# A change to a kernel

A Trainium2 kernel in raw Bass. Each change is traced through the code before it is run; then its result is given, and at the end why.

## The inputs

From the reference program:

~~~python
D_MODEL = 2048
BATCH = 1
SEQ = 256
DEPTH = 2
CHUNK = 64
QBLOCK = 128
N_A_LAYERS = DEPTH // 2
N_B_LAYERS = DEPTH - N_A_LAYERS
EXPAND = 2
W_A = EXPAND * D_MODEL
POOL_WINDOWS = (2, 4, 8, 16)
N_POOL_GROUPS = len(POOL_WINDOWS)
G_A = W_A // N_POOL_GROUPS
N_HEADS = 16
QK_NOPE = 128
QK_ROPE = 64
QK_HEAD = QK_NOPE + QK_ROPE
V_HEAD = 128
KV_LORA = 512
Q_LORA = 512
W_B = N_HEADS * V_HEAD
ROPE_THETA = 10000.0
EPS = 1e-6
DEPTH_2 = 1
HEAD_DIM = 64
A_HEADS = 16
A_KV_HEADS = 2
WINDOW = 128
BLOCK = 128
B_HEADS = 16
KV_RANK = 256
IDX_HEADS = 16
IDX_DIM = 64
TOPK_MAX = 256
NUM_BUCKETS = 32
MAX_DISTANCE = 128
D_FF = 5632
CONV_WIDTH = 3
NEG_INF = -1e30
IDX_SCALE = IDX_DIM ** -0.5 * IDX_HEADS ** -0.5
MIX_WIDTH = (A_HEADS + B_HEADS) * HEAD_DIM
A_Q = A_HEADS * HEAD_DIM
A_KV = A_KV_HEADS * HEAD_DIM
B_Q = B_HEADS * HEAD_DIM
I_Q = IDX_HEADS * IDX_DIM
IN_WIDTH = A_Q + 2 * A_KV + B_Q + KV_RANK + I_Q + IDX_DIM + IDX_HEADS
_drawn_inputs = setup_inputs
def setup_inputs(seed=0):
    out = dict(first_inputs(seed))
    for name, value in second_inputs(seed + 1).items():
        if name != "x":
            out[name + "_2"] = value
    return out
def setup_inputs(seed=0):
    import zlib
    import numpy as np
    out = dict(_drawn_inputs(seed))
    spreads = {}
    factors = {'a_norm_g': 3.294,
     'a_scale': 4.562,
     'kv_norm_g': 8.0,
     'kv_latent_g': 8.0,
     'k_norm_g': 8.0,
     'b_norm_g': 8.0,
     'b_q_latent_g': 8.0,
     'b_q_norm_g': 8.0,
     'norm_attn_2': 17.196,
     'attn_sinks_2': 64.0,
     'kv_norm_2': 64.0,
     'norm_ffn_2': 33.792,
     'conv_b_2': 62.104,
     'norm_final_2': 7.812,
     'b_mod_2': 3.54,
     'rel_bias_2': 8.0}
    for name, (base, spread) in spreads.items():
        noise = np.random.default_rng([zlib.crc32(name.encode()), seed]).standard_normal(out[name].shape)
        drawn = base * np.exp(spread * noise) if base else spread * noise
        out[name] = __import__('jax').numpy.asarray(drawn.astype(out[name].dtype))
    for name, factor in factors.items():
        out[name] = (out[name] * factor).astype(out[name].dtype)
    return out
~~~

## The kernel

This version passes the check below. Parts that the changes do not touch are left out, as marked.

~~~python
from contextlib import ExitStack, contextmanager
import numpy as np
import concourse.bass as bass
from concourse import mybir
F32 = mybir.dt.float32
F32R = mybir.dt.float32r
I32 = mybir.dt.int32
ALU = mybir.AluOpType
ACT = mybir.ActivationFunctionType
AX = mybir.AxisListType
P = 128
TOK = 256
HALVES = TOK // P
D = 2048
KD = D // P
# ... lines 16 to 23 left out
NOPE, ROPE, VD, LORA = 128, 64, 128, 512
# ... lines 25 to 42 left out
RING = 4
AHEAD = 3
SLAB_K = 2
SLAB_N = 512
SLAB = SLAB_K * SLAB_N
SC = P + TOK
V_A_NORM, V_A_SCALE, V_KV_NORM, V_KV_LAT, V_B_NORM, V_Q_LAT = 0, 16, 48, 64, 68, 84
# ... lines 50 to 52 left out
TWO_PI_A = 6.28125
TWO_PI_B = float(np.float32(np.round((2 * np.pi - TWO_PI_A) * 2 ** 21) / 2 ** 21))
TWO_PI_C = float(2 * np.pi - TWO_PI_A - TWO_PI_B)
ROUND = 1.5 * 2 ** 23
PI_CLAMP = 3.1415925
def constants():
# ... lines 59 to 72 left out
    parts["inv_freq"] = np.tile(np.float32(10000.0) ** (-np.arange(0, ROPE, 2, dtype=np.float32) / np.float32(ROPE)), 4)[:, None]
# ... lines 74 to 86 left out
    return np.ascontiguousarray(np.concatenate([a.astype(np.float32) for a in parts.values()], 1)), cols
class Count:
    def __init__(self):
        self.base, self.k, self.i, self.per = 0, 0, None, 0
    def enter(self, i, per):
        self.i, self.per, self.base, self.k = i, per, self.base + self.k, 0
    def leave(self, n):
        assert self.k == self.per, (self.k, self.per)
        self.base, self.k, self.i = self.base + n * self.per, 0, None
    def step(self, n=1):
        self.k += n
    def value(self, add=0):
        v = self.base + self.k + add
        return v if self.i is None else self.i * self.per + v
    def total(self):
        assert self.i is None
        return self.base + self.k
    def slot(self, ring):
        assert self.i is None or self.per % ring == 0
        return (self.base + self.k) % ring
    def turn(self, ring, add=0):
        v = (self.base + self.k) // ring + add
        return v if self.i is None else self.i * (self.per // ring) + v
# ... lines 110 to 117 left out
def two_block_kernel(nc, t, out, cols):
    fixed = ExitStack()
    with fixed:
        def sb(name, shape, dt=F32, scope=fixed):
            return scope.enter_context(nc.sbuf_tensor(name, shape, dt))
        def sem(name):
            return fixed.enter_context(nc.semaphore(name))
        xT = sb("xT", [P, KD, TOK])
        h_hi = sb("h_hi", [P, KD, TOK], F32R)
        h_lo = sb("h_lo", [P, KD, TOK], F32R)
# ... lines 128 to 130 left out
        tmp = [sb(f"tmp{s}", [P, 4, TOK]) for s in range(2)]
# ... lines 132 to 136 left out
        rms_inv = sb("rms_inv", [P, TOK])
# ... lines 138 to 144 left out
        cos = sb("cos", [P, TOK])
        sin = sb("sin", [P, TOK])
        def tab(name, a=0, b=None, rows=P):
            lo, hi = cols[name]
            return table[0:rows, lo + a:(hi if b is None else lo + b)]
        acc = [fixed.enter_context(nc.psum_tensor(f"acc{s}", [P, 4, TOK], F32)) for s in range(2)]
        sums = fixed.enter_context(nc.psum_tensor("sums", [P, 2, 512], F32))
        side = fixed.enter_context(nc.psum_tensor("side", [P, 2, 512], F32))
        rms_sum, lat_sum = sums[:, 0, 0:TOK], sums[:, 1, 0:TOK]
# ... lines 154 to 169 left out
        with ExitStack() as scope:
            hk_hi = sb("hk_hi", [P, KD, TOK], F32R, scope)
            hk_lo = sb("hk_lo", [P, KD, TOK], F32R, scope)
        with ExitStack() as scope:
            c_hi = sb("c_hi", [P, 4, TOK], F32R, scope)
            c_lo = sb("c_lo", [P, 4, TOK], F32R, scope)
            q_hi = sb("q_hi", [P, 4, TOK], F32R, scope)
            q_lo = sb("q_lo", [P, 4, TOK], F32R, scope)
            gate_b = sb("gate_b", [P, HEADS, TOK], F32, scope)
            kr_raw = sb("kr_raw", [P, TOK], F32, scope)
            kr_swap = sb("kr_swap", [P, TOK], F32, scope)
            kr_rot = sb("kr_rot", [P, TOK], F32, scope)
            kr_sq = sb("kr_sq", [ROPE, TOK], F32, scope)
            kq = [sb(f"kq{s}", [P, 4, TOK], F32, scope) for s in range(2)]
            qr = [sb(f"qr{s}", [P, TOK], F32, scope) for s in range(2)]
            vs = [sb(f"vs{s}", [P, HALVES, 2 * VD], F32, scope) for s in range(2)]
# ... lines 186 to 192 left out
            m_probT = sb("m_probT", [P, 2, SC], F32, scope)
            m_out = sb("m_out", [P, 2, TOK], F32, scope)
            m_max = sb("m_max", [P, 2, 2], F32, scope)
            m_neg = sb("m_neg", [P, 2, 2], F32, scope)
            m_sum = sb("m_sum", [P, 2, 2], F32, scope)
            m_inv = sb("m_inv", [P, 2, 2], F32, scope)
            pos = sb("pos", [P, TOK], I32, scope)
            angle = kq[1]
        mod_scope.close()
        with ExitStack() as scope:
            proj = sb("proj", [P, PROJ, TOK], F32, scope)
            bias = sb("bias", [P, HEADS, TOK], F32, scope)
            kiwi = sb("kiwi", [KW, TOK], F32, scope)
            ki_dup = sb("ki_dup", [P, TOK], F32, scope)
            ka_dup = sb("ka_dup", [P, 2, TOK], F32, scope)
# ... lines 208 to 233 left out
        raw_landed = [sem(f"raw_landed{s}") for s in range(RING)]
        hi_ready = sem("hi_ready")
        lo_ready = sem("lo_ready")
        slab_used = sem("slab_used")
        acc_taken = [sem(f"acc_taken{s}") for s in range(2)]
        ident_in, table_in, vec_in, x_in, rel_in, pos_in, bias_in, bias_out, sinks_in = map(sem, (
            "ident_in", "table_in", "vec_in", "x_in", "rel_in", "pos_in", "bias_in", "bias_out", "sinks_in"))
# ... lines 241 to 248 stand in the diff
        mod_landed = [sem(f"mod_landed{s}") for s in range(2)]
        lat_sq, lat_stat, lat_std, lat_norm, lat_hi_ready, lat_lo_ready = map(sem, (
            "lat_sq", "lat_stat", "lat_std", "lat_norm", "lat_hi_ready", "lat_lo_ready"))
        angle_ready, trig_ready, kr_ready, kr_done = map(sem, ("angle_ready", "trig_ready", "kr_ready", "kr_done"))
        m_ksq, m_sq, m_swapped, m_folded, gate_ready, m_stat, m_std, m_recip, m_diag_ready, m_spread, m_kinv_ready, m_qk, m_score, m_max_ready, m_exp, m_prob_ready, \
            m_turned, m_turned_in, m_pv, m_out_ready, m_mix_hi, mix_lo = map(sem, (
                "m_ksq", "m_sq", "m_swapped", "m_folded", "gate_ready", "m_stat", "m_std", "m_recip", "m_diag_ready", "m_spread", "m_kinv_ready", "m_qk", "m_score", "m_max_ready",
                "m_exp", "m_prob_ready", "m_turned", "m_turned_in", "m_pv", "m_out_ready", "m_mix_hi", "mix_lo"))
        side_done, side_taken, bias_ready = map(sem, ("side_done", "side_taken", "bias_ready"))
        idx_dots, idx_relu, idx_added = map(sem, ("idx_dots", "idx_relu", "idx_added"))
        att = []
        for kind in ("win", "sel"):
            att.append({n: sem(f"{kind}_{n}") for n in (
                "score", "max", "exp", "inv", "prob", "turned", "turned_in", "pv", "mix_hi", "mix_lo")})
        conv_silu_ready, f_hi_ready, f_lo_ready = map(sem, ("conv_silu_ready", "f_hi_ready", "f_lo_ready"))
        fin_ready, fin_turned = sem("fin_ready"), sem("fin_turned")
        y_stored = [sem(f"y_stored{s}") for s in range(2)]
        y_copied = sem("y_copied")
        dve_step = sem("dve_step")
        mod_started = sem("mod_started")
        mod_step = sem("mod_step")
# ... lines 270 to 281 left out
        def _(sp):
# ... lines 283 to 289 left out
            def stream(w, rows, row0, col0, n=SLAB_N):
                for r in range(0, rows, SLAB_K * P):
                    load(w[bass.ds(row0 + r, SLAB_K * P), bass.ds(col0, n)], SLAB_K, n)
# ... lines 293 to 300 left out
            for row, swapped, g in ((V_KR, V_KRS, t["k_norm_g"]), (V_QR, V_QRS, t["b_q_norm_g"][0])):
                for rep in range(2):
                    sp.dma_start(rows[0][row:row + 1, rep * ROPE:(rep + 1) * ROPE], g[NOPE:QK].unsqueeze(0)).then_inc(vec_in, 16)
                    for half in range(2):
                        lo = rep * ROPE + half * (ROPE // 2)
                        frm = NOPE + (1 - half) * (ROPE // 2)
                        sp.dma_start(rows[0][swapped:swapped + 1, lo:lo + ROPE // 2],
                                     g[frm:frm + ROPE // 2].unsqueeze(0)).then_inc(vec_in, 16)
# ... lines 309 to 311 left out
            with loop(sp, GROUPS, [(slabs, 56)]) as g:
                for half in range(2):
                    stream(a_in, D, 0, g * G_A + half * SLAB_N)
                for half in range(2):
                    stream(a_in, D, 0, g * G_A + (W_A + half * SLAB_N))
                for half in range(2):
                    stream(a_group, G_A, g * G_A, half * SLAB_N)
# ... lines 319 to 326 stand in the diff
            def pair(p):
                stream(t["kv_w_b"], LORA, 0, p * 512)
                stream(t["b_w_q_b"][0], LORA, 0, p * 384, 384)
            with loop(sp, PAIRS // 2, [(slabs, 8)]) as i:
                pair(i * 2)
                pair(i * 2 + 1)
            for w in (t["b_w_out"][0],):
                with loop(sp, 2, [(slabs, 16)]) as i:
                    for m in range(2):
                        stream(w, D, 0, i * 1024 + m * SLAB_N)
            w_in = t["w_in_2"][0]
            with loop(sp, 3, [(slabs, 16)]) as i:
                for m in range(2):
                    stream(w_in, D, 0, i * 1024 + m * SLAB_N)
            stream(w_in, D, 0, 6 * SLAB_N)
# ... lines 342 to 374 left out
        def _(gp):
            gp.wait_ge(csilu_ready, 1)
# ... lines 377 to 382 left out
            with loop(gp, 6, [(slabs, 2 * KD), (steps, 4 * KD - 2)]) as v:
                mod_load(v, 0)
                mod_load(v, 1)
                gp.wait_ge(mod_ready, v + 1)
                for j in range(2 * KD):
                    s, k = j % 2, j // 2
                    a = mod_acc[:, s * 1024:(s + 1) * 1024]
                    gp.wait_ge(mod_landed[s], slabs.turn(2, 1) * 16)
                    gp.sem_inc(mod_started, 1)
                    slabs.step()
                    if k == 0:
                        gp.tensor_scalar(a, mod_raw[s][:, :], silu_c[:, 0:1], 1.0, ALU.mult, ALU.mult).then_inc(mod_step, 1)
                        steps.step()
                    else:
                        gp.tensor_scalar(mod_raw[s][:, :], mod_raw[s][:, :], silu_c[:, k:k + 1], 1.0, ALU.mult, ALU.mult)\
                            .then_inc(mod_step, 1)
                        steps.step()
                        gp.wait_ge(mod_step, steps.value())
                        gp.tensor_tensor(a, a, mod_raw[s][:, :], ALU.add).then_inc(mod_step, 1)
                        steps.step()
# ... lines 403 to 408 stand in the diff
                                 tab(kind).unsqueeze(1).broadcast_to([P, HEADS, TOK]), ALU.add).then_inc(bias_ready, 1)
            def scale(kind):
                for p in range(TILES):
                    gp.wait_ge(att[kind]["inv"], p + 1)
                    pr, inv = prob[p % AHEAD], a_inv[p % AHEAD]
                    for half, (lo, hi) in enumerate(((0, P), (P, SC))):
                        for e in range(2):
                            last = gp.tensor_scalar(pr[:, e, lo:hi], pr[:, e, lo:hi], inv[:, half, e:e + 1], 1.0, ALU.mult, ALU.mult)
                    last.then_inc(att[kind]["prob"], 1)
            bias_mask("window_mask", 0)
# ... lines 419 to 424 stand in the diff
            def split(n):
                for _ in range(n):
                    s = slabs.slot(RING)
                    act.wait_ge(raw_landed[s], slabs.turn(RING, 1) * 16)
                    act.wait_ge(slab_used, slabs.value(1))
                    act.activation(w_hi[s][:, :], raw[s][:, :], ACT.Copy).then_inc(hi_ready, 1)
                    slabs.step()
            def split_queries(n):
                for _ in range(n):
                    s = slabs.slot(RING)
                    act.wait_ge(raw_landed[s], slabs.turn(RING, 1) * 16)
# ... lines 436 to 440 left out
            def product(n):
                done.step(n)
                act.wait_ge(slab_used, done.value(RING))
                s = macros.slot(2)
                return s
            def taken(ins):
                ins.then_inc(acc_taken[macros.slot(2)], 1)
                macros.step()
            vec_src = [
                (0, V_A_NORM, 16, t["a_norm_g"][0]), (0, V_A_SCALE, 32, t["a_scale"][0]), (0, V_KV_NORM, 16, t["kv_norm_g"]),
                (0, V_KV_LAT, 4, t["kv_latent_g"]), (0, V_B_NORM, 16, t["b_norm_g"][0]), (0, V_Q_LAT, 4, t["b_q_latent_g"][0]),
# ... lines 452 to 457 left out
            act.dma_start(pos[:, :], t["positions"][0:1, :].broadcast_to([P, TOK])).then_inc(pos_in, 16)
            def square(m, buffers=tmp):
                if m >= 2:
                    act.wait_ge(sq_summed, groups.value(-1))
                act.activation(buffers[m % 2][:, :, :], xT[:, 4 * m:4 * m + 4, :], ACT.Square).then_inc(sq_ready, 1)
                groups.step()
# ... lines 464 to 482 stand in the diff
                    norms.step()
                    act.wait_ge(norm_ready, norms.value())
                    x = tmp[j // 2 % 2][:, j % 2 * 2:j % 2 * 2 + 2, :]
                    if shift is None:
                        last = act.activation(hi[:, 2 * j:2 * j + 2, :], x, ACT.Copy)
                    else:
                        for n in range(2):
# ... lines 490 to 496 stand in the diff
            pools = Count()
            with loop(act, GROUPS, [(slabs, 56), (done, 56), (macros, 10), (pools, 2)]) as g:
                def pooled_hi(q):
                    pools.step()
                    act.wait_ge(pool_ready, pools.value())
                    act.activation(pool_hi[:, 4 * q:4 * q + 4, :], tmp[q][:, :, :], ACT.Copy).then_inc(pool_hi_ready, 1)
                def y_split(q):
                    act.wait_ge(acc_taken[macros.slot(2)], macros.turn(2, 2))
                    macros.step()
                    act.activation(y_hi[:, 4 * q:4 * q + 4, :], tmp[q][:, :, :], ACT.Copy).then_inc(y_hi_ready, 1)
                done.step(16)
# ... lines 508 to 513 left out
                for q in range(2):
                    s = product(8)
# ... lines 516 to 527 left out
            def latent(a, b):
                after_taken()
                act.activation(b[:, :, :], a[:, :, :], ACT.Square).then_inc(lat_sq, 1)
                lats.step()
            def latent_split(a, hi, k):
                act.wait_ge(lat_stat, lats.value())
                act.activation(rms_std[:, :], lat_sum, ACT.Sqrt, bias=eps[:, :], scale=1.0 / (k * P)).then_inc(lat_std, 1)
                act.wait_ge(lat_norm, lats.value())
                act.activation(hi[:, :, :], a[:, 0:k, :], ACT.Copy).then_inc(lat_hi_ready, 1)
            def swap_halves(o, x):
                for n in range(2):
                    to, x0 = n * ROPE, x[n]
# ... lines 540 to 542 left out
            h_split(hi=hk_hi)
            split(4)
            for m in range(2):
                square(m, kq)
            h_split()
# ... lines 548 to 565 stand in the diff
                if m == 3:
                    split_queries(2)
                done.step(8)
                after_taken()
                act.activation(gate_b[:, 4 * m:4 * m + 4, :], tmp[m % 2][:, :, :], ACT.Silu).then_inc(gate_ready, 1)
                if m == 1:
                    act.wait_ge(angle_ready, 1)
                    act.activation(sin[:, :], angle[:, 0, :], ACT.Sin)
                    act.activation(cos[:, :], angle[:, 1, :], ACT.Sin).then_inc(trig_ready, 1)
            def bias_store(n):
                h = slice(n * HEADS // 2, (n + 1) * HEADS // 2)
                act.dma_start(bias_lines[h, :, :], lines[h, :].unsqueeze(1).broadcast_to([HEADS // 2, P, SC])).then_inc(bias_out, 16)
            act.wait_ge(line_ready, 1)
            bias_store(0)
            pairs = Count()
            def m_stage_k(slot):
                s = product(2)
                macros.step()
                act.wait_ge(m_pv, pairs.value(1))
                act.activation(vs[slot][:, :, :], acc[s][:, 2:4, :], ACT.Copy)
                act.activation(tmp[0][:, 0:2, :], acc[s][:, 0:2, :], ACT.Square).then_inc(m_ksq, 1)
            def m_stage_q():
                s = product(2)
                macros.step()
                act.activation(tmp[0][:, 2:4, :], acc[s][:, 0:2, :], ACT.Square)
                act.activation(qr_sq[:, :], acc[s][:, 2, :], ACT.Square).then_inc(m_sq, 1)
                return s
            def m_swap(s):
                act.wait_ge(m_qk, pairs.value(1))
                swap_halves(qr_swap, (acc[s][0:ROPE, 2, :], acc[s][ROPE:P, 2, :])).then_inc(m_swapped, 1)
# ... lines 596 to 611 left out
            def m_hi(p):
                outs.step()
                act.wait_ge(m_out_ready, outs.value())
                act.activation(h_hi[:, bass.ds(p * 2, 2), :], m_out[:, :, :], ACT.Copy).then_inc(m_mix_hi, 1)
# ... lines 616 to 675 left out
            act.activation(tmp[0][:, 0:2, :], proj[:, T_C:T_C + 2, :], ACT.Square).then_inc(lat_sq, 1)
# ... lines 677 to 686 left out
            def attention(kind):
                sm = att[kind]
                for step in range(TILES + 3):
# ... lines 690 to 695 left out
                    if step - 3 >= 0:
                        p = step - 3
                        act.wait_ge(sm["pv"], p + 1)
                        act.activation(h_hi[:, p + kind * TILES, :], sums[:, p % 2, 0:TOK], ACT.Copy).then_inc(sm["mix_hi"], 1)
# ... lines 700 to 717 left out
            for o in ([kb[:, 4 * n:4 * n + 4, :] for n in range(2)], [vb_tok[:, n, :] for n in range(2)]):
                done.step(2)
                act.wait_ge(slab_used, done.value(RING))
# ... lines 721 to 764 left out
        def _(dve):
            slabs, done, macros, norms, lats, steps = (Count() for _ in range(6))
            dve.sem_inc(lo_ready, RING)
# ... lines 768 to 771 left out
            def link(ins):
                steps.step()
                ins.then_inc(dve_step, 1)
                dve.wait_ge(dve_step, steps.value())
            def split(n):
                for _ in range(n):
                    s = slabs.slot(RING)
                    dve.wait_ge(hi_ready, slabs.value(1))
                    dve.tensor_tensor(w_lo[s][:, :], raw[s][:, :], f32(w_hi[s][:, :]), ALU.subtract).then_inc(lo_ready, 1)
                    slabs.step()
# ... lines 782 to 789 left out
            def product(n):
                done.step(n)
                dve.wait_ge(slab_used, done.value(RING))
                return macros.slot(2)
            def taken(ins):
                ins.then_inc(acc_taken[macros.slot(2)], 1)
                macros.step()
# ... lines 797 to 800 left out
            for m in range(4):
                dve.wait_ge(x_turned, m + 1)
                dve.tensor_copy(xT[:, 4 * m:4 * m + 4, :], acc[m % 2][:, :, :]).then_inc(x_ready, 1)
            split(RING)
            def norm_root():
                norms.step()
                dve.wait_ge(std_ready, norms.value())
                link(dve.reciprocal(rms_inv[:, :], rms_std[:, :]))
            def norm(gain, shift=None, inv=True, hi=h_hi, lo=h_lo):
                first = h_lows.total()
                def part(j):
                    return tmp[j // 2 % 2][:, j % 2 * 2:j % 2 * 2 + 2, :]
                def scaled(j):
                    if j >= 4:
                        dve.wait_ge(h_lo_ready, first + j - 3)
# ... lines 816 to 821 left out
                    last.then_inc(norm_ready, 1)
                def low(j):
                    h_lows.step()
                    dve.wait_ge(h_hi_ready, h_lows.value())
# ... lines 826 to 832 left out
                    last.then_inc(h_lo_ready, 1)
# ... lines 834 to 855 left out
            def take_mod(v):
# ... lines 857 to 859 left out
                dve.tensor_tensor(m, side[:, 1, 0:KD], vec[:, bass.ds(v * KD + V_BMOD, KD)], ALU.add).then_inc(mod_ready, 1)
            dve.wait_ge(table_in, 16)
            pools, ys = Count(), Count()
            with loop(dve, GROUPS, [(slabs, 56), (done, 56), (macros, 10), (pools, 2), (ys, 2), (steps, 6), (mods, 1)]) as g:
                window = (g * g * g + g * 5) // 3 + 2
                def pool(q):
# ... lines 866 to 875 left out
                    dve.scalar_tensor_tensor(tmp[q][:, :, :], tmp[q][:, :, :], table[:, bass.ds(g + cols["rwindow"][0], 1)],
                                             acc[s][:, :, :], ALU.mult, ALU.subtract).then_inc(acc_taken[s], 1)
                    dve.wait_ge(acc_taken[s], macros.turn(2, 2))
                    macros.step()
                    dve.tensor_copy(tmp[q][:, :, 0:PAD], first16[:, :, :]).then_inc(pool_ready, 1)
                def pooled_lo(q):
# ... lines 882 to 884 left out
                    dve.tensor_tensor(pool_lo[:, c, :], tmp[q][:, :, :], f32(pool_hi[:, c, :]), ALU.subtract).then_inc(pool_lo_ready, 1)
# ... lines 886 to 891 left out
                def y_low(q):
# ... lines 893 to 895 left out
                    dve.tensor_tensor(y_lo[:, c, :], tmp[q][:, :, :], f32(y_hi[:, c, :]), ALU.subtract).then_inc(y_lo_ready, 1)
# ... lines 897 to 921 left out
            norm(lambda c: col(V_KV_NORM + c), inv=False, hi=hk_hi, lo=hk_lo)
# ... lines 923 to 926 left out
            inv4 = rms_inv[:, :].unsqueeze(1).broadcast_to([P, 4, TOK])
            def latent(a, k, gain, hi, lo, src=None):
                lats.step()
                dve.wait_ge(lat_std, lats.value())
                link(dve.reciprocal(lat_inv[:, :], rms_std[:, :]))
                for n in range(k):
                    last = dve.scalar_tensor_tensor(a[:, n, :], (src or (lambda n: a[:, n, :]))(n), col(gain + n),
                                                    lat_inv[:, :], ALU.mult, ALU.mult)
                last.then_inc(lat_norm, 1)
                dve.wait_ge(lat_hi_ready, lats.value())
# ... lines 937 to 950 stand in the diff
                link(dve.tensor_copy(angle[:, 2, :], pos[:, :]))
                link(dve.tensor_scalar(angle[:, 2, :], angle[:, 2, :], tab("inv_freq"), None, ALU.mult))
                for n, quarter in ((0, 0.0), (1, 0.25)):
                    link(dve.tensor_scalar(angle[:, 3, :], angle[:, 2, :], float(1 / (2 * np.pi)), quarter, ALU.mult, ALU.add))
                    link(dve.tensor_scalar(angle[:, 3, :], angle[:, 3, :], ROUND, None, ALU.add))
                    link(dve.tensor_scalar(angle[:, 3, :], angle[:, 3, :], -ROUND, None, ALU.add))
                    link(dve.scalar_tensor_tensor(angle[:, n, :], angle[:, 3, :], -TWO_PI_A, angle[:, 2, :], ALU.mult, ALU.add))
                    link(dve.scalar_tensor_tensor(angle[:, n, :], angle[:, 3, :], -TWO_PI_B, angle[:, n, :], ALU.mult, ALU.add))
                    link(dve.scalar_tensor_tensor(angle[:, n, :], angle[:, 3, :], -TWO_PI_C, angle[:, n, :], ALU.mult, ALU.add))
                    link(dve.tensor_scalar(angle[:, n, :], angle[:, n, :], quarter * float(2 * np.pi), None, ALU.add))
                    last = dve.tensor_scalar(angle[:, n, :], angle[:, n, :], PI_CLAMP, -PI_CLAMP, ALU.min, ALU.max)
                    if n == 0:
                        link(last)
                last.then_inc(angle_ready, 1)
            def rope_keys():
                dve.wait_ge(trig_ready, 1)
                link(dve.tensor_scalar(sin[:, :], sin[:, :], tab("rope_sign"), None, ALU.mult))
                dve.wait_ge(kr_ready, 1)
                dve.scalar_tensor_tensor(kr_rot[:, :], kr_raw[:, :], col(V_KR), cos[:, :], ALU.mult, ALU.mult)
                link(dve.scalar_tensor_tensor(kr_swap[:, :], kr_swap[:, :], col(V_KRS), sin[:, :], ALU.mult, ALU.mult))
                dve.tensor_tensor(kr_rot[:, :], kr_rot[:, :], kr_swap[:, :], ALU.add).then_inc(kr_done, 1)
            dve.wait_ge(line_sum, 1)
            dve.tensor_copy(lines[:, :], side[0:2 * HEADS, 1, 0:SC]).then_inc(line_ready, 1)
            for m in range(4):
# ... lines 975 to 978 left out
                    rope_angles()
                if m == 2:
                    rope_keys()
                s = product(8)
                if m >= 2:
                    dve.wait_ge(gate_ready, m - 1)
                taken(dve.tensor_tensor(tmp[m % 2][:, :, :], acc[s][:, :, :], inv4, ALU.mult))
            take_mod(4)
            pairs, heads = Count(), Count()
            def m_take_q(slot):
                pairs.step()
                dve.wait_ge(m_swapped, pairs.value())
                s = product(2)
                dve.tensor_scalar(kq[slot][:, 2:4, :], acc[s][:, 0:2, :], col(V_QN), None, ALU.mult)
                taken(dve.scalar_tensor_tensor(qr[slot][:, :], acc[s][:, 2, :], col(V_QR), cos[:, :], ALU.mult, ALU.mult))
                link(dve.scalar_tensor_tensor(qr_swap[:, :], qr_swap[:, :], col(V_QRS), sin[:, :], ALU.mult, ALU.mult))
                dve.tensor_tensor(qr[slot][:, :], qr[slot][:, :], qr_swap[:, :], ALU.add).then_inc(m_qk, 1)
            def m_take_k(slot):
                dve.wait_ge(m_ksq, pairs.value(1))
                s = product(2)
                taken(dve.tensor_scalar(kq[slot][:, 0:2, :], acc[s][:, 0:2, :], col(V_KN), None, ALU.mult))
                sq = tmp[0][0:ROPE, 0:2, :]
                dve.tensor_tensor(sq, sq, kr_sq[:, :].unsqueeze(1).broadcast_to([ROPE, 2, TOK]), ALU.add).then_inc(m_folded, 1)
# ... lines 1002 to 1096 left out
            def attention(kind):
# ... lines 1098 to 1120 left out
                def mix_low(p):
                    dve.wait_ge(sm["mix_hi"], p + 1)
                    c = p + kind * TILES
                    dve.tensor_tensor(h_lo[:, c, :], sums[:, p % 2, 0:TOK], f32(h_hi[:, c, :]), ALU.subtract).then_inc(sm["mix_lo"], 1)
# ... lines 1125 to 1235 left out
        def _(pe):
            slabs, macros, groups, h_groups, lats = (Count() for _ in range(5))
            pe.sem_inc(slab_used, RING)
# ... lines 1239 to 1242 left out
            def w_slot(k, n):
# ... lines 1244 to 1246 left out
                pe.wait_ge(lo_ready, slabs.value(RING + 1))
# ... lines 1248 to 1253 left out
            def gemm(n_slabs, x_hi, x_lo, tiles, k=SLAB_K, n=SLAB_N, before=None, x0=0):
                a = acc[set_free()]
                for s in range(n_slabs):
                    hi, lo = w_slot(k, n)
                    if before:
                        before(s)
                    for i, (c0, rows) in enumerate(tiles):
                        o = a[0:rows, i, :]
                        for kk in range(k):
                            x = s * k + kk + x0
                            first = s == 0 and kk == 0 and i % 2 == 0
                            end = s == n_slabs - 1 and kk == k - 1 and (i % 2 == 1 or i == len(tiles) - 1)
                            mm(o, hi[:, kk, c0:c0 + rows], x_hi[:, x, :], start=first)
                            mm(o, hi[:, kk, c0:c0 + rows], x_lo[:, x, :])
                            last = mm(o, lo[:, kk, c0:c0 + rows], x_hi[:, x, :], stop=end)
                    last.then_inc(slab_used, 1)
                    slabs.step()
            four = [(i * P, P) for i in range(4)]
            def sum_squares(k_tiles, o, x, first, end):
                for n in range(k_tiles):
                    last = mm(o, ones[:, 0:P], x[:, n, :], start=first and n == 0, stop=end and n == k_tiles - 1)
                return last
            def norm_sums(buffers=tmp):
                for m in range(4):
# ... lines 1278 to 1283 stand in the diff
                return before
            pe.wait_ge(ident_in, 16)
            pe.wait_ge(x_in, 16)
            for m in range(4):
                if m >= 2:
                    pe.wait_ge(x_ready, m - 1)
                for n in range(4):
                    for half in range(HALVES):
                        c = (4 * m + n) * P
                        last = pe.transpose(acc[m % 2][:, n, half * P:(half + 1) * P], x_tok[:, half, c:c + P], ident)
                last.then_inc(x_turned, 1)
            pe.wait_ge(const_set, 1)
            norm_sums()
# ... lines 1297 to 1300 left out
            mods = Count()
            def mod_sum():
                mods.step()
                pe.wait_ge(mod_step, mods.value() * (4 * KD - 2))
                for n in range(KD):
                    last = mm(side[:, 1, n:n + 1], mod_acc[:, n * P:(n + 1) * P], ones[:, 0:1], start=n == 0, stop=n == KD - 1)
                last.then_inc(mod_summed, 1)
            pools, ys = Count(), Count()
            with loop(pe, GROUPS, [(slabs, 56), (macros, 10), (pools, 2), (ys, 2), (mods, 1)]) as g:
                for m in range(4):
                    gemm(8, h_hi, h_lo, four, before=h_ready(0))
# ... lines 1312 to 1317 left out
                for m in range(2):
                    gemm(4, pool_hi, pool_lo, four, before=pooled)
                pools.step(2)
                for m in range(4):
                    gemm(4, y_hi, y_lo, four, before=gated)
                ys.step(2)
# ... lines 1324 to 1336 stand in the diff
            pe.wait_ge(mod_ready, 5)
            mm(side[0:2 * HEADS, 1, 0:SC], rel[:, :], tab("onehot", rows=BUCKETS), start=True, stop=True).then_inc(line_sum, 1)
            with loop(pe, 2, [(slabs, 16), (macros, 2)]) as i:
                for m in range(2):
                    gemm(8, h_hi, h_lo, four)
            pe.wait_ge(line_ready, 1)
            mod_sum()
            pairs, heads = Count(), Count()
            pe.wait_ge(lat_lo_ready, 2)
            pe.wait_ge(kr_done, 1)
            pe.wait_ge(mod_ready, 6)
            def m_keys(between=None):
                a = acc[set_free()]
                for s in range(2):
                    hi, lo = w_slot(2, 512)
                    for e in range(2):
                        for kk in range(2):
                            x = 2 * s + kk
                            c = slice(e * (NOPE + VD), e * (NOPE + VD) + NOPE)
                            mm(a[:, e, :], hi[:, kk, c], c_hi[:, x, :], start=s == 0 and kk == 0 and e == 0)
                            mm(a[:, e, :], hi[:, kk, c], c_lo[:, x, :])
                            mm(a[:, e, :], lo[:, kk, c], c_hi[:, x, :], stop=s == 1 and kk == 1 and e == 1)
                    for half in range(HALVES):
                        o = a[:, 2 + half, :].rearrange("p (e d) -> p e d", e=2)
                        tok = slice(half * P, (half + 1) * P)
                        for kk in range(2):
# ... lines 1363 to 1365 left out
                            mm(o, c_hi[:, x, tok], v_hi, start=s == 0 and kk == 0 and half == 0)
# ... lines 1367 to 1401 left out
            def m_output(slot):
                pe.wait_ge(m_turned_in, heads.value())
                for e in range(2):
                    d = slice(e * VD, (e + 1) * VD)
                    last = weigh(sums[:, 0, e * TOK:(e + 1) * TOK], vs[slot][:, 0, d], vs[slot][:, 1, d], m_probT[:, e, :], e == 0, e == 1)
                last.then_inc(m_pv, 1)
            def m_scores(slot):
                pe.wait_ge(m_qk, pairs.value(1))
                for e in range(2):
                    for half, (lo, n) in enumerate(((0, P), (P, TOK))):
                        tok = slice(half * P, (half + 1) * P)
                        o = side[:, e, lo:lo + n]
                        mm(o, kq[slot][:, 2 + e, tok], kq[slot][:, e, 0:n], start=half == 0)
                        r = slice(e * ROPE, (e + 1) * ROPE)
                        last = mm(o, qr[slot][r, tok], kr_rot[r, 0:n], stop=half == 1)
                last.then_inc(m_score, 1)
            def m_spreads(s):
                if s == 0:
                    return
                pe.wait_ge(m_diag_ready, pairs.value())
                mm(sums[:, 1, :], ones[:, 0:P], m_diag[:, :], start=True, stop=True).then_inc(m_spread, 1)
                heads.step()
            m_keys()
            m_queries()
            m_keys(lambda: m_sums(first=True))
            m_scores(0)
            m_queries(m_spreads)
            with loop(pe, PAIRS // 2 - 1, [(slabs, 8), (macros, 4), (pairs, 2), (heads, 2)]) as i:
                for a in range(2):
# ... lines 1431 to 1448 left out
                    m_output(1)
                if s == 7:
                    pe.wait_ge(mix_lo, PAIRS)
# ... lines 1452 to 1458 stand in the diff
                    gemm(8, h_hi, h_lo, four, before=h_ready(24))
            gemm(8, h_hi, h_lo, four, before=lambda s: s == 2 and latent_sum(tmp[0], 2))
            by = macros.total() - 2
            pe.wait_ge(acc_taken[by % 2], by // 2 + 2)
            pe.wait_ge(mod_ready, 7)
            for n in range(2):
                mm(side[:, 0, n * TOK:(n + 1) * TOK], tab(f"dup{n}"), proj[:, T_KA, :], start=n == 0, stop=n == 1)
# ... lines 1466 to 1469 left out
            gemm(2, h_hi, h_lo, [(0, KW)], k=8, n=KW)
            pe.wait_ge(acc_taken[(macros.total() - 1) % 2], (macros.total() - 1) // 2 + 2)
            pe.wait_ge(side_taken, 1)
            mm(side[:, 1, 0:TOK], tab("dup0", rows=HD), kiwi[0:HD, :], start=True, stop=True)
            pe.wait_ge(std_ready, 3)
# ... lines 1475 to 1524 left out
            pe.wait_ge(lat_lo_ready, 3)
# ... lines 1526 to 1550 left out
            with loop(pe, 2, [(slabs, 8), (macros, 2)]) as i:
                for m in range(2):
                    gemm(4, h_hi, h_lo, four)
            for s in range(2):
                pe.wait_ge(acc_taken[s], (macros.total() + 1 - s) // 2 + 1)
            attention(1)
            pe.wait_ge(att[1]["mix_lo"], TILES)
# ... lines 1558 to 1564 stand in the diff
                    gemm(8, h_hi, h_lo, four, before=before)
            def ff_down(a):
                ffs.step()
                pe.wait_ge(f_lo_ready, ffs.value())
                for m in range(4):
                    gemm(2, f_hi[a], f_lo[a], four)
            ff_up(h_ready(32))
            with loop(pe, FBLOCKS // 2, [(slabs, 48), (macros, 12), (ffs, 2)]) as i:
                for a in range(2):
# ... lines 1574 to 1580 stand in the diff
                pe.wait_ge(fin_ready, m + 1)
                if m >= 2:
                    pe.wait_ge(y_copied, m - 1)
                for half in range(HALVES):
                    for n in range(4):
                        last = pe.transpose(acc_banks[m % 2][:, half, n * P:(n + 1) * P], tmp[m % 2][:, n, half * P:(half + 1) * P], ident)
                last.then_inc(fin_turned, 1)
INPUTS = ("x", "positions", "a_norm_g", "a_w_in", "a_w_group", "a_scale", "a_w_out", "kv_norm_g", "kv_w_a", "kv_latent_g",
          "kv_w_b", "k_norm_g", "b_norm_g", "b_w_in", "b_q_latent_g", "b_w_q_b", "b_q_norm_g", "b_w_out", "c_2",
          "w_mod_2", "b_mod_2", "norm_attn_2", "w_in_2", "attn_sinks_2", "kv_norm_2", "w_uk_2", "w_uv_2", "rel_bias_2",
          "w_out_2", "norm_ffn_2", "w_up_2", "conv_w_2", "conv_b_2", "w_down_2", "norm_final_2")
def kernel(**inputs):
# ... lines 1593 to 1596 left out
    arrays = {name: np.ascontiguousarray(inputs[name]) for name in INPUTS}
# ... lines 1598 to 1604 left out
~~~

## The check

Each version is built for the chip and then run in the instruction-level simulator with its race detector on. The run must end, and the outputs must be finite and agree with the reference within bounds. A version can fail by a data race, a semaphore race, a deadlock, NaN or inf, wrong values, a read of memory that it has not written, or a refusal by the build. The simulator fills memory that was never written with NaN and refuses most reads of bytes that still belong to an earlier tile.

## Change 1, to the kernel above

~~~diff
--- before.py
+++ after.py
@@ -241,8 +241,8 @@
         const_set, x_turned, vec_turned, vec_ready, line_sum, line_ready = map(sem, (
             "const_set", "x_turned", "vec_turned", "vec_ready", "line_sum", "line_ready"))
         x_ready = sem("x_ready")
-        sq_ready, sq_summed, std_ready, norm_ready, h_hi_ready, h_lo_ready = map(sem, (
-            "sq_ready", "sq_summed", "std_ready", "norm_ready", "h_hi_ready", "h_lo_ready"))
+        sq_ready, sq_folded, sq_summed, std_ready, norm_ready, h_hi_ready, h_lo_ready = map(sem, (
+            "sq_ready", "sq_folded", "sq_summed", "std_ready", "norm_ready", "h_hi_ready", "h_lo_ready"))
         pool_ready, pool_hi_ready, pool_lo_ready = map(sem, ("pool_ready", "pool_hi_ready", "pool_lo_ready"))
         y_hi_ready, y_lo_ready = map(sem, ("y_hi_ready", "y_lo_ready"))
         csilu_ready, mod_summed, mod_ready = map(sem, ("csilu_ready", "mod_summed", "mod_ready"))
@@ -319,8 +319,8 @@
                 for m in range(4):
                     stream(a_out, G_A, g * G_A, m * SLAB_N)
             stream(t["kv_w_a"], D, 0, 0)
+            stream(t["b_w_in"][0], D, 0, 0)
             load(t["kv_w_a"][:, LORA:LORA + ROPE], KD, ROPE)
-            stream(t["b_w_in"][0], D, 0, 0)
             with loop(sp, 2, [(slabs, 16)]) as i:
                 for m in range(2):
                     stream(t["b_w_in"][0], D, 0, i * 1024 + (m + 1) * SLAB_N)
@@ -403,6 +403,12 @@
                     gp.wait_ge(mod_step, steps.value())
                     if j + 2 < 2 * KD:
                         mod_load(v, j + 2)
+            def fold(n):
+                for m in range(2):
+                    gp.wait_ge(sq_ready, 4 * n + 2 + m)
+                    gp.tensor_tensor(tmp[0][:, :, :], tmp[0][:, :, :], tmp[1][:, :, :], ALU.add).then_inc(sq_folded, 1)
+                    gp.wait_ge(sq_folded, 2 * (n - 2) + m + 1)
+            fold(2)
             def bias_mask(kind, n):
                 gp.wait_ge(bias_in, 16 * (n + 1))
                 gp.tensor_tensor(bias[:, :, :], bias[:, :, :],
@@ -419,6 +425,8 @@
             scale(0)
             bias_mask("causal_mask", 1)
             scale(1)
+            fold(3)
+            fold(4)
         @block.scalar
         def _(act):
             slabs, done, macros, groups, lats = (Count() for _ in range(5))
@@ -464,19 +472,20 @@
             def tiles_final(m):
                 by = macros.total() - 4 + m
                 act.wait_ge(acc_taken[by % 2], by // 2 + 2)
-            def root():
-                act.wait_ge(sq_summed, groups.value())
+            sums_done, folds = Count(), Count()
+            def root(n):
+                sums_done.step(n)
+                act.wait_ge(sq_summed, sums_done.value())
                 act.activation(rms_std[:, :], rms_sum, ACT.Sqrt, bias=eps[:, :], scale=1.0 / D).then_inc(std_ready, 1)
-            def squares(first=False):
+            def squares():
                 for m in range(4):
-                    if first:
-                        act.wait_ge(x_ready, m + 1)
-                    else:
-                        tiles_final(m)
-                    square(m)
-                if first:
-                    split(RING)
-                root()
+                    tiles_final(m)
+                    if m >= 2:
+                        folds.step()
+                        act.wait_ge(sq_folded, folds.value())
+                    act.activation(tmp[min(m, 1)][:, :, :], xT[:, 4 * m:4 * m + 4, :], ACT.Square).then_inc(sq_ready, 1)
+                    groups.step()
+                root(2)
             norms = Count()
             def h_split(shift=None, hi=h_hi):
                 for j in range(KD // 2):
@@ -490,7 +499,11 @@
                             c = 2 * j + n
                             last = act.activation(hi[:, c, :], x[:, n, :], ACT.Identity, bias=mod[:, shift, c:c + 1])
                     last.then_inc(h_hi_ready, 1)
-            squares(first=True)
+            for m in range(4):
+                act.wait_ge(x_ready, m + 1)
+                square(m)
+            split(RING)
+            root(4)
             act.wait_ge(vec_ready, 1)
             act.activation(silu_c[:, :], vec[:, V_C:V_C + KD], ACT.Silu).then_inc(csilu_ready, 1)
             h_split()
@@ -548,18 +561,19 @@
             split(4)
             for m in range(2, 4):
                 square(m, kq)
-            root()
-            split(1)
-            done.step(8 + 1 + 8)
+            root(4)
+            done.step(8 + 8 + 1)
             latent(kq[0], kq[1])
+            split(2)
+            latent_split(kq[0], c_hi, 4)
+            split(3)
+            latent(kq[0], kq[1])
+            split(3)
             after_taken()
             act.activation(kr_sq[:, :], kr_raw[0:ROPE, :], ACT.Square)
             act.activation(kr_raw[ROPE:P, :], kr_raw[0:ROPE, :], ACT.Copy)
             swap_halves(kr_swap, (kr_raw, kr_raw)).then_inc(kr_ready, 1)
-            latent_split(kq[0], c_hi, 4)
-            split(8)
-            act.wait_ge(lat_lo_ready, 1)
-            latent(kq[0], kq[1])
+            split(1)
             latent_split(kq[0], q_hi, 4)
             for m in range(4):
                 split(8 if m < 3 else 6)
@@ -937,14 +951,16 @@
                 dve.tensor_tensor(lo[:, :, :], a[:, 0:k, :], f32(hi[:, :, :]), ALU.subtract).then_inc(lat_lo_ready, 1)
             s = product(8)
             taken(dve.tensor_tensor(kq[0][:, :, :], acc[s][:, :, :], inv4, ALU.mult))
-            split(1)
-            s = product(1)
-            taken(dve.tensor_tensor(kr_raw[0:ROPE, :], acc[s][0:ROPE, 0, :], rms_inv[0:ROPE, :], ALU.mult))
+            split(2)
             latent(kq[0], 4, V_KV_LAT, c_hi, c_lo)
-            split(8)
+            split(3)
             dve.wait_ge(lat_lo_ready, 1)
             s = product(8)
             taken(dve.tensor_tensor(kq[0][:, :, :], acc[s][:, :, :], inv4, ALU.mult))
+            split(3)
+            s = product(1)
+            taken(dve.tensor_tensor(kr_raw[0:ROPE, :], acc[s][0:ROPE, 0, :], rms_inv[0:ROPE, :], ALU.mult))
+            split(1)
             latent(kq[0], 4, V_Q_LAT, q_hi, q_lo)
             def rope_angles():
                 dve.wait_ge(pos_in, 16)
@@ -1278,6 +1294,14 @@
                     groups.step()
                     pe.wait_ge(sq_ready, groups.value())
                     sum_squares(4, rms_sum, buffers[m % 2], m == 0, m == 3).then_inc(sq_summed, 1)
+            folds = Count()
+            def folded_sums():
+                folds.step(2)
+                groups.step(4)
+                pe.wait_ge(sq_folded, folds.value())
+                sum_squares(4, rms_sum, tmp[0], True, False).then_inc(sq_summed, 1)
+                pe.wait_ge(sq_ready, groups.value())
+                sum_squares(4, rms_sum, tmp[1], False, True).then_inc(sq_summed, 1)
             def h_ready(base):
                 def before(s):
                     pe.wait_ge(h_lo_ready, base + s + 1)
@@ -1324,13 +1348,16 @@
                 mod_sum()
             gemm(8, hk_hi, hk_lo, four, before=h_ready(8))
             norm_sums(kq)
-            gemm(1, hk_hi, hk_lo, [(0, ROPE)], k=KD, n=ROPE)
             def latent_sum(x, k):
                 lats.step()
                 pe.wait_ge(lat_sq, lats.value())
                 sum_squares(k, lat_sum, x, True, True).then_inc(lat_stat, 1)
-            latent_sum(kq[1], 4)
-            gemm(8, h_hi, h_lo, four, before=h_ready(16))
+            def query_latent(s):
+                h_ready(16)(s)
+                if s == 4:
+                    latent_sum(kq[1], 4)
+            gemm(8, h_hi, h_lo, four, before=query_latent)
+            gemm(1, hk_hi, hk_lo, [(0, ROPE)], k=KD, n=ROPE)
             latent_sum(kq[1], 4)
             pe.wait_ge(rel_in, 16)
             pe.wait_ge(table_in, 16)
@@ -1452,7 +1479,7 @@
             gemm(8, h_hi, h_lo, four, before=last_pair)
             for m in range(1, 4):
                 gemm(8, h_hi, h_lo, four)
-            norm_sums()
+            folded_sums()
             mod_sum()
             with loop(pe, 3, [(slabs, 16), (macros, 2)]) as i:
                 for m in range(2):
@@ -1558,7 +1585,7 @@
             with loop(pe, 2, [(slabs, 8), (macros, 2)]) as i:
                 for m in range(2):
                     gemm(4, h_hi, h_lo, four, x0=TILES)
-            norm_sums()
+            folded_sums()
             ffs = Count()
             def ff_up(before=None):
                 for m in range(2):
@@ -1574,7 +1601,7 @@
                     ff_up()
                     ff_down(a)
             ff_down(0)
-            norm_sums()
+            folded_sums()
             for s in range(2):
                 pe.wait_ge(acc_taken[s], (macros.total() + 1 - s) // 2 + 1)
             for m in range(4):
~~~

### Trace

1. The diff, hunk by hunk.
 - Semaphores: adds `sq_folded`.
 - SP: `stream(t["b_w_in"][0], D, 0, 0)` moves ahead of the 64-column `kv_w_a` load.
 - GpSimd: `fold(n)` adds `tmp[1]` into `tmp[0]`; `fold(2)` runs after the mod loop, `fold(3)` and `fold(4)` after `scale(1)`.
 - ACT: `root(n)` counts `sums_done`; `squares()` writes `tmp[0]` once and `tmp[1]` three times; the first norm is written out inline.
 - ACT and DVE latent section: splits, latents and the `kr_raw` take are reordered.
 - PE: `folded_sums` replaces three `norm_sums()`; the first `latent_sum` moves inside the query gemm at `s == 4`; the rope gemm on `hk_hi`, `hk_lo` moves after the query gemm.

2. Fold counts. Two norms precede, so `sq_ready` = 8 and `sq_summed` = 8. Norm 2: ACT squares to `tmp[0]` (9) and `tmp[1]` (10). GpSimd waits 4*2+2 = 10, adds, `sq_folded` = 1. ACT at m=2 waits 1, writes `tmp[1]` (11). GpSimd waits 11, adds, 2. ACT at m=3 waits 2, writes `tmp[1]` (12). PE waits `sq_folded` 2, sums `tmp[0]`; waits `sq_ready` 12, sums `tmp[1]`; `sq_summed` = 10. `root(2)` has 4+4+2 = 10. Norm 3 uses 14, 15 and folds 3, 4; norm 4 uses 18, 19 and folds 5, 6. All agree, and PE's `folds` waits 2, 4, 6.

3. Can the in-place add race? GpSimd waits on its own `sq_folded` before the second add, ACT rewrites `tmp[1]` only after the add that read it, and DVE writes `tmp` only after `std_ready`, which follows `sq_summed`. Operands are F32 in SBUF, legal for GpSimd. The two PE sums form one group in bank `sums[:, 0]`, start only on the first. Closed.

4. Can GpSimd reach `fold(2)` in time? The mod loop's last trip waits `mod_ready` 6, given by `take_mod(4)` before the pair loop, and needs nothing from norm 2. PE's sixth `mod_sum()` comes after `folded_sums()` and only reads what that trip produced. `bias_mask` and `scale` after it serve attention, which follows norm 2. `fold(3)` comes after `scale(1)`, whose consumer ends before norm 3. No cycle.

5. Slabs. Number them from kv: kv 0-7, query 8-15, rope 16. SP and PE now both take this order. Does ACT split far enough before it blocks in `latent_split`? ACT and DVE run `split(RING)` before the group loop, so they lead by 4; the loop splits 56 per trip and the lead stays. ACT enters kv with 0-3 split, and its two `split(4)` cover 4-11. The new `split(2)` adds 12 and 13.

6. In `gemm`, `w_slot` precedes `before(s)`, so PE at s=4 needs slab 12 split first. ACT's 12 needs slab 8 used and 13 needs 9, both reached at s=0 and s=1. DVE also has `split(2)` before `latent`. So slab 12 is ready, PE reaches `latent_sum(kq[1], 4)`, and `lat_stat` = 1 releases ACT. Then `split(3)` gives 14, 15, 16, needing 10, 11, 12 used. The following `split(3)` and `split(1)` give 17-20. The lead of 4 over 17 is kept. No deadlock.

7. Accumulator slots. Order kv, query, rope on PE equals the take order on DVE (`kq[0]`, `kq[0]`, `kr_raw`) and ACT's two `latent` and one bare `after_taken()`. `done` still totals 17. `kq[0]` is rewritten after `lat_hi_ready` and after the DVE subtract; DVE waits `lat_lo_ready` 1. `kq[1]` is rewritten after the query macro is taken, which follows the first `latent_sum`. Closed.

8. New read position: the rope gemm reads `hk_hi` and `hk_lo` after latent 1 has finished. Who owns those bytes then? `hk_hi`, `hk_lo` are allocated in one `ExitStack` that closes, and the next `ExitStack` opens directly with `c_hi, c_lo, q_hi, q_lo, gate_b, kr_raw, ...`. Sizes per partition: `hk_hi` 16*256*4 = 16384 bytes, `hk_lo` the same. `c_hi`, `c_lo`, `q_hi`, `q_lo` are 4096 each, together 16384, exactly over `hk_hi`; `gate_b` is 16384, exactly over `hk_lo`; `kr_raw` and `kq` start beyond 32768. That fits `kq` serving as square buffers while `hk_*` is live.

9. So is `c_hi` written before the rope gemm reads? ACT copies `act.activation(hi[:, :, :], a[:, 0:k, :], ACT.Copy)` into `c_hi` after `lat_stat` 1 and `lat_norm` 1. DVE writes `c_lo` after `lat_hi_ready`. Only then does DVE run `split(3)`, which includes slab 16. The rope gemm's `pe.wait_ge(lo_ready, ...)` needs slab 16. Therefore both latent writes precede the rope gemm on every schedule. In the old order the rope gemm stood before `latent_sum`, so its reads preceded `lat_stat` 1; that protection is gone.

10. Result by hand: `hk_hi[:, 0:4, :]` now holds the normalised latent hi part and `hk_hi[:, 4:8, :]` its small low part. Tiles 8-15 are intact, since `q_hi` waits for `lat_stat` 2, after the rope gemm; `hk_lo` is intact since `gate_b` comes later. Half of the contraction for `kr_raw` uses foreign values, all finite.

11. Is it a race instead? The VectorE queue is strict FIFO by the Trainium skill (PSUM page, engine and sequencer instructions), and the `c_hi` write was waited for through `lat_hi_ready`. The `c_lo` write is followed on DVE by the subtract whose increment PE awaits. Writes are ordered before reads, so the clash is an ordered overwrite. The bytes were written, and every use of these handles comes after their scope has closed at build time, so a refusal as stale memory is less likely than plain wrong numbers.

12. Reach of the error: `kr_raw` feeds `kr_rot`, which enters every head's scores, and `kr_sq`, which enters the key norm. All 16 heads are affected through `k_norm_g` scaled by 8, and the residual carries it to the output.

13. Weighing: folds, slab counts and slots close. The one certain fault is the rope gemm reading `hk_hi` under `c_hi` and `c_lo`. The forecast is finite, wrong values; a refused read of another tensor's bytes is second, a reported race third.

Verdict before the run: it gives wrong values (chance of passing: 5 in 100).

### Result

The version read memory that it had not written, or went out of bounds.

~~~text
RuntimeError: Attempt to read data for sbuf tensor hk_hi (id: 53) accessed memory that's potentially conflicting with
  - c_hi (line 122, 
~~~

## Trying a fix

Steps 8 and 9 found this overlap. The message's `hk_hi` (id 53) is the rope gemm's operand and `c_hi` the tensor that took its bytes; line 122 is the `return` in `sb`, and the text after it is cut. Both `c_hi` and `c_lo` need other bytes.

~~~diff
--- before.py
+++ after.py
@@ -172,16 +172,16 @@
             hk_lo = sb("hk_lo", [P, KD, TOK], F32R, scope)
         with ExitStack() as scope:
-            c_hi = sb("c_hi", [P, 4, TOK], F32R, scope)
-            c_lo = sb("c_lo", [P, 4, TOK], F32R, scope)
-            q_hi = sb("q_hi", [P, 4, TOK], F32R, scope)
-            q_lo = sb("q_lo", [P, 4, TOK], F32R, scope)
-            gate_b = sb("gate_b", [P, HEADS, TOK], F32, scope)
+            vs = [sb(f"vs{s}", [P, HALVES, 2 * VD], F32, scope) for s in range(2)]
             kr_raw = sb("kr_raw", [P, TOK], F32, scope)
             kr_swap = sb("kr_swap", [P, TOK], F32, scope)
             kr_rot = sb("kr_rot", [P, TOK], F32, scope)
             kr_sq = sb("kr_sq", [ROPE, TOK], F32, scope)
+            q_hi = sb("q_hi", [P, 4, TOK], F32R, scope)
+            q_lo = sb("q_lo", [P, 4, TOK], F32R, scope)
+            gate_b = sb("gate_b", [P, HEADS, TOK], F32, scope)
+            c_hi = sb("c_hi", [P, 4, TOK], F32R, scope)
             kq = [sb(f"kq{s}", [P, 4, TOK], F32, scope) for s in range(2)]
             qr = [sb(f"qr{s}", [P, TOK], F32, scope) for s in range(2)]
-            vs = [sb(f"vs{s}", [P, HALVES, 2 * VD], F32, scope) for s in range(2)]
+            c_lo = sb("c_lo", [P, 4, TOK], F32R, scope)
             qr_swap = sb("qr_swap", [P, TOK], F32, scope)
             qr_sq = sb("qr_sq", [P, TOK], F32, scope)
~~~

The low 32768 bytes now hold `vs`, the `kr_` tensors, `q_hi`, `q_lo` and `gate_b`, all written after the rope gemm. `c_hi` and `c_lo` lie beyond, while `kq`, `qr` and the total keep their places. A pass is likely. The remaining risk is an overlap with a tensor of the next scope, whose early load may stand in left-out lines, or a fault elsewhere in the folds. Chance of passing: 84 in 100.

The patched version passed the check.

The run confirms that moving `c_hi` and `c_lo` off the bytes of `hk_hi` suffices for the check; the patched version was not run on a chip. It cures the fault, adds no wait, and keeps the late rope gemm and the folds. "Both `c_hi` and `c_lo` need other bytes" is too strong: putting the gemm back before the first `latent_sum`, with its slab and its take, would also protect them. The new layout rests on write order: each tensor now placed in the low 32768 bytes must be first written after the rope gemm has read `hk_hi` and `hk_lo`.

## Why change 1 failed

The simulator refused a read through `hk_hi` of bytes that `c_hi` now holds, as the message shows. Before the change the rope gemm preceded the first `latent_sum` on PE. The Trainium skill's page on TensorE says that matmuls complete in program order, so `lat_stat` 1 implied that the gemm had read its operands.

On a chip, by the code, half of the `hk_hi` tiles in the `kr_raw` contraction would hold latent values (not run).

The trace in hindsight. Steps 8 to 10 found the cause. Step 11 went wrong: it held that "a refusal as stale memory is less likely than plain wrong numbers" because the bytes had been written and the handles outlive their scope. The stated check words its rule as a refusal of bytes that still belong to an earlier tile, and it makes no exception for finite bytes. The run shows that the simulator also refuses a read through an old tensor of bytes that a later one has taken.

Such a read stops the run before any output is compared. So step 13 ranked the outcomes in the wrong order, and the spread in step 12 is not reached in the simulator.

The byte sums of step 8 and the forced order of step 9 hold. The patched version changed only the places of tensors and passed, so the trace missed no second fault that this check finds.

To carry over. When a change moves a read of a tensor whose scope has closed past the first write of a tensor allocated over its bytes, expect the simulator to refuse the read even if every access is ordered and the data is finite. Find which increment used to hold back the new owner's first write until the old reader had finished; then restore that order, or give those bytes to tensors that are first written after the read.
